# A change to a kernel

A Trainium2 kernel in raw Bass. Each change is traced through the code before it is run; then its result is given, and at the end why.

## The inputs

From the reference program:

~~~python
D_MODEL = 1024
BATCH = 1
SEQ = 512
DEPTH = 1
SSD_D_INNER = 1024
SSD_HEADDIM = 64
SSD_HEADS = SSD_D_INNER // SSD_HEADDIM
SSD_GROUPS = 2
SSD_HPG = SSD_HEADS // SSD_GROUPS
SSD_STATE = 128
CONV_WIDTH = 3
CHUNK = 128
SSD_CONV_DIM = SSD_D_INNER + 2 * SSD_GROUPS * SSD_STATE
MLA_HEADS = 16
QK_NOPE = 64
QK_ROPE = 32
V_HEAD = 64
Q_LORA = 384
KV_LORA = 256
Q_BLOCK = 128
ROPE_THETA = 10000.0
PEER_HEADS = 8
N_KEYS = 128
N_EXPERTS = N_KEYS * N_KEYS
KEY_HALF = 128
PEER_TOPK = 16
TOK_BLOCK = 128
EPS = 1e-6
IN_SIZES = (SSD_D_INNER, SSD_CONV_DIM, 2 * SSD_HEADS, Q_LORA, KV_LORA, QK_ROPE, 2 * D_MODEL)
IN_COLS = sum(IN_SIZES)
kernel_name = "hybrid_ssd_mla_peer_block"
_drawn_inputs = setup_inputs
def setup_inputs(seed: int = 0) -> dict:
    key = jax.random.key(seed)
    ks = jax.random.split(key, 32)
    f32 = jnp.float32
    nrm = lambda k, shape, scale: jax.random.normal(k, shape, f32) * scale
    gain = lambda k, n: 1.0 + 0.1 * jax.random.normal(k, (n,), f32)
    x = jax.random.normal(ks[0], (BATCH, SEQ, D_MODEL), f32)
    offsets = jax.random.randint(ks[1], (BATCH, 1), 0, 4096, dtype=jnp.int32)
    positions = offsets + jnp.arange(SEQ, dtype=jnp.int32)[None, :]
    dt_init_f = jnp.exp(jax.random.uniform(ks[6], (SSD_HEADS,), f32, math.log(1e-3), math.log(1e-1)))
    dt_init_b = jnp.exp(jax.random.uniform(ks[7], (SSD_HEADS,), f32, math.log(1e-3), math.log(1e-1)))
    inv_softplus = lambda t: t + jnp.log(-jnp.expm1(-t))
    return {
        "x": x,
        "positions": positions,
        "norm_mix_w": gain(ks[2], D_MODEL),
        "w_in": nrm(ks[3], (D_MODEL, IN_COLS), D_MODEL ** -0.5),
        "conv_w": nrm(ks[4], (CONV_WIDTH, SSD_CONV_DIM), CONV_WIDTH ** -0.5),
        "conv_b": nrm(ks[5], (SSD_CONV_DIM,), 0.02),
        "dt_bias_fwd": inv_softplus(dt_init_f),
        "dt_bias_bwd": inv_softplus(dt_init_b),
        "a_log_fwd": jnp.log(jax.random.uniform(ks[8], (SSD_HEADS,), f32, 1.0, 16.0)),
        "a_log_bwd": jnp.log(jax.random.uniform(ks[9], (SSD_HEADS,), f32, 1.0, 16.0)),
        "d_skip": gain(ks[10], SSD_HEADS),
        "ssd_norm_w": gain(ks[11], SSD_D_INNER),
        "q_a_norm_w": gain(ks[12], Q_LORA),
        "w_q_b": nrm(ks[13], (Q_LORA, MLA_HEADS * (QK_NOPE + QK_ROPE)), Q_LORA ** -0.5),
        "kv_a_norm_w": gain(ks[14], KV_LORA),
        "w_kv_b": nrm(ks[15], (KV_LORA, MLA_HEADS * (QK_NOPE + V_HEAD)), KV_LORA ** -0.5),
        "w_proj_ssd": nrm(ks[16], (SSD_D_INNER, D_MODEL), SSD_D_INNER ** -0.5),
        "w_proj_mla": nrm(ks[17], (MLA_HEADS * V_HEAD, D_MODEL), (MLA_HEADS * V_HEAD) ** -0.5),
        "w_out": nrm(ks[18], (D_MODEL, D_MODEL), D_MODEL ** -0.5),
        "norm_ffn_w": gain(ks[19], D_MODEL),
        "peer_w_q": nrm(ks[20], (D_MODEL, PEER_HEADS * 2 * KEY_HALF), D_MODEL ** -0.5),
        "peer_sub_keys": nrm(ks[21], (2, N_KEYS, KEY_HALF), KEY_HALF ** -0.5),
        "peer_u": nrm(ks[22], (N_EXPERTS, D_MODEL), D_MODEL ** -0.5),
        "peer_v": nrm(ks[23], (N_EXPERTS, D_MODEL), 0.5),
        "norm_final_w": gain(ks[24], D_MODEL),
    }
def setup_inputs(seed=0):
    import zlib
    import numpy as np
    out = dict(_drawn_inputs(seed))
    spreads = {}
    factors = {'q_a_norm_w': 3.229}
    for name, (base, spread) in spreads.items():
        noise = np.random.default_rng([zlib.crc32(name.encode()), seed]).standard_normal(out[name].shape)
        drawn = base * np.exp(spread * noise) if base else spread * noise
        out[name] = jnp.asarray(drawn.astype(out[name].dtype))
    for name, factor in factors.items():
        out[name] = (out[name] * factor).astype(out[name].dtype)
    return out
~~~

## The kernel

This version passes the check below. Parts that the changes do not touch are left out, as marked.

~~~python
import math
import numpy as np
import concourse.bass as bass
from concourse import mybir
F32 = mybir.dt.float32
F32R = mybir.dt.float32r
BF16 = mybir.dt.bfloat16
U32 = mybir.dt.uint32
I32 = mybir.dt.int32
ALU = mybir.AluOpType
ACT = mybir.ActivationFunctionType
AX_X = mybir.AxisListType.X
P = 128
EPS = 1e-6
CHUNK = 128
N_GROUPS = 2
HEADDIM = 64
QK_NOPE, QK_ROPE, V_HEAD = 64, 32, 64
QK = QK_NOPE + QK_ROPE
ROPE_THETA = 10000.0
# ... lines 21 to 26 stand in the diff
    def __init__(self, eng, sem):
        self.eng, self.sem, self.n, self.shift = eng, sem, 0, 0
    def did(self, ins):
        self.n += 1
        ins.then_inc(self.sem, 1)
        return self.n
    def wait(self, n=None):
        self.eng.wait_ge(self.sem, self.shift + (self.n if n is None else n))
# ... lines 35 to 47 stand in the diff
    D_INNER = ssd_norm_w.shape[0]
    HEADS = d_skip.shape[0]
    HPG = HEADS // N_GROUPS
    GD = D_INNER // N_GROUPS
    CONV_DIM = conv_b.shape[0]
    CT_N = CONV_DIM // P
    XS_CT = D_INNER // P
    Q_LORA, KV_LORA = q_a_norm_w.shape[0], kv_a_norm_w.shape[0]
    KQ, KKV = Q_LORA // P, KV_LORA // P
    A_HEADS = w_proj_mla.shape[0] // V_HEAD
# ... lines 58 to 61 left out
    P_HEADS = peer_w_q.shape[1] // (2 * P)
    N_I = peer_u.shape[0] // P
    SCALE = float(QK) ** -0.5
    assert S == 512 and D == 1024 and P_HEADS * TOPK == P and N_I == P and CHUNK == P
    def at(name, kb, shape, dt=F32):
        return nc.alloc_sbuf_tensor_at(name, shape, dt, offset=int((17 + kb) * KB))
    ident = at("ident", 0, [P, P])
# ... lines 69 to 71 left out
    iota = at("iota", 2, [P, P])
# ... lines 73 to 86 left out
    epsc = at("epsc", 10.75, [P, 4])
    rsum = at("rsum", 10.875, [P, 16])
    nmx = at("nmx", 10.9375, [P, 16])
    X = at("X", 12, [P, TT, D])
# ... lines 91 to 98 left out
    BT = at("BT", 140, [P, N_GROUPS, S])
# ... lines 100 to 127 left out
    QT = at("QT", 145, [P, 2, 2, S])
    KT = at("KT", 153, [P, 2, 2, S])
    Vt = at("Vt", 161, [P, 2, TT, 2, V_HEAD])
    Pr = at("Pr", 165, [P, 2, S])
    PT = at("PT", 169, [P, 2, TT, P])
    u2tok = at("u2tok", 108, [P, TT, D])
    rt = at("rt", 108, [P, 3, S])
    sc = at("sc", 124, [P, TT, 2 * P_HEADS, P])
    cur = at("cur", 156, [P, 2 * P_HEADS, P])
    pick = at("pick", 164, [P, 2 * P_HEADS, P])
    qT = at("qT", 172, [P, 2, S])
    cand = at("cand", 176, [P, P_HEADS, TOPK * TOPK])
    cand2 = at("cand2", 184, [P, P_HEADS, TOPK * TOPK])
    skraw = at("skraw", 192, [P, 2, P])
    skT = at("skT", 193, [P, 2, P])
    topv = at("topv", 194, [P, 2 * P_HEADS, TOPK])
    topi = at("topi", 195, [P, 2 * P_HEADS, TOPK], U32)
    topf = at("topf", 196, [P, 2 * P_HEADS, TOPK])
    best = at("best", 197, [P, P_HEADS, TOPK])
    bpos = at("bpos", 197.5, [P, P_HEADS, TOPK], U32)
    bab = at("bab", 198, [P, 2, P_HEADS, TOPK], U32)
# ... lines 149 to 174 stand in the diff
    def cols(w, lo, n):
        return w.rearrange("(k p) n -> p k n", p=P)[:, :, lo:lo + n]
    kvv = w_kv_b.rearrange("(k p) n -> p k n", p=P)
# ... lines 178 to 185 left out
    for j in range(2 * D // 256):
        chunks.append(("gate", j, cols(w_in, GATE0 + 256 * j, 256), KD, 256, "act"))
    for j in range(D // 256):
# ... lines 189 to 192 left out
    for j in range(D // 256):
        chunks.append(("pmla", j, cols(w_proj_mla, 256 * j, 256), KD, 256, "dve"))
    for j in range(D // 256):
# ... lines 196 to 198 left out
    NCH = len(chunks)
    first = {}
# ... lines 201 to 219 left out
    w_lo = sem("w_lo")
# ... lines 221 to 277 left out
    def act_turn(e, name, k, hi, col):
# ... lines 279 to 281 left out
        e.activation(hi, ps[:, ts_bank(n), :], ACT.Copy, scale=scale).then_inc(ts_hi, 1)
    def dve_turn(e, name, k, hi, lo, col):
# ... lines 284 to 286 left out
        e.scalar_tensor_tensor(out=lo, in0=ps[:, ts_bank(n), :], scalar=scale, in1=hi.bitcast(F32),
                               op0=ALU.mult, op1=ALU.subtract).then_inc(ts_lo, 1)
    def act_hi(e, c):
# ... lines 290 to 293 left out
        e.activation(part(wH, c), raw(c), ACT.Copy).then_inc(w_hi, 1)
    def dve_lo(e, c):
# ... lines 296 to 298 left out
        e.tensor_tensor(part(wL, c), raw(c), part(wH, c).bitcast(F32), ALU.subtract).then_inc(w_lo, 1)
    def pe_weights(e, c):
        e.wait_ge(w_lo, c + 1)
# ... lines 302 to 304 left out
    def product3(e, out_ap, pairs, first_mm=True, last_mm=True):
        n = 3 * len(pairs)
        i = 0
        for lh, ll, rh, rl in pairs:
            for a, b in ((lh, rh), (lh, rl), (ll, rh)):
                ins = e.matmul(out_ap, a, b, start=first_mm and i == 0, stop=last_mm and i == n - 1)
                i += 1
        return ins
    def pe_channels(e, c, hi, lo):
        pe_weights(e, c)
        wh, wl = part3(wH, c), part3(wL, c)
        for m in range(2):
            cs = slice(m * P, (m + 1) * P)
# ... lines 318 to 320 left out
    def pe_tokens(e, c, hi, lo):
# ... lines 322 to 324 left out
        for m in range(2):
            for h in range(2):
                ts = slice((2 * m + h) * P, (2 * m + h + 1) * P)
# ... lines 328 to 374 left out
    def over(ap, n):
        return ap.unsqueeze(2).broadcast_to([ap.shape[0], ap.shape[1], n])
# ... lines 377 to 388 left out
        for v, dst in ((dt_bias_fwd, dtb[:, 0:HEADS]), (dt_bias_bwd, dtb[:, HEADS:2 * HEADS]),
                       (a_log_fwd, aneg[:, 0:HEADS]), (a_log_bwd, aneg[:, HEADS:2 * HEADS]),
                       (d_skip, dsk[:]), (rope_inv, inv[:])):
# ... lines 392 to 436 left out
    def pe_front(e):
# ... lines 438 to 444 left out
        def turn_conv(ct):
            e.wait_ge(cact_done, ct + 1)
            wait_if(e, ct_out, ct - 1)
            src = cact[:, ct % 2, :] if ct < XS_CT else BT[:, ct - XS_CT, :]
# ... lines 449 to 475 left out
    def pe_ssd(e):
# ... lines 477 to 489 left out
        def rows(n):
            c, g, hf = n // 4, n // 2 % 2, n % 2
# ... lines 492 to 495 left out
            for d in range(2):
# ... lines 497 to 499 left out
                for h in range(4):
                    col = d * HEADS + g * HPG + hf * 4 + h
# ... lines 502 to 505 left out
        for n in range(4 * NSC):
            c, g, hf = n // 4, n // 2 % 2, n % 2
            tok = slice(c * P, (c + 1) * P)
# ... lines 509 to 679 left out
    def act_ssd(e):
        for n in range(4 * NSC):
# ... lines 682 to 684 left out
            for d in range(2):
                for h in range(4):
                    col = d * HEADS + g * HPG + hf * 4 + h
# ... lines 688 to 756 left out
    def dve_front(e, o):
# ... lines 758 to 779 left out
        o.did(e.scalar_tensor_tensor(out=trig[:, 3], in0=trig[:, 2], scalar=-1.0, in1=trig[:, 2], op0=ALU.mult, op1=ALU.max))
# ... lines 781 to 783 left out
        def conv_out(ct):
            e.wait_ge(ct_tr, ct + 1)
            dst = xtok[:, :, ct * P:(ct + 1) * P] if ct < XS_CT else Btok[:, :, (ct - XS_CT) * P:(ct - XS_CT + 1) * P]
            e.tensor_copy(dst, ps[:, 4 + ct % 2, :].rearrange("p (t n) -> p t n", t=TT)).then_inc(ct_out, 1)
        for c, (stage, j, *_) in enumerate(chunks[:first["pssd"]]):
# ... lines 789 to 846 left out
            if stage == "gate" and j == 2:
# ... lines 848 to 851 left out
                e.tensor_tensor(sdt[:, 5], ps[:, 6, 128:256].rearrange("p (t h) -> p t h", t=TT), sdt[:, 2],
                                ALU.subtract).then_inc(acs_out, 1)
# ... lines 854 to 863 left out
    def dve_ssd(e, o):
        e.wait_ge(gemm_done, 2 * first["pssd"])
        def fac(k, c, d):
            return over(sdt[:, k, c, d * HEADS:(d + 1) * HEADS], HD)
        for i in range(NSC - 1):
# ... lines 869 to 872 left out
            for d in range(2):
                c = i if d == 0 else NSC - 1 - i
                for g in range(N_GROUPS):
                    n = 4 * i + 2 * d + g
                    dst = prev[:, d, g, i, :]
                    if i == 0:
# ... lines 879 to 881 left out
                        e.tensor_copy(dst, ps[:, 6 + n % 2, :]).then_inc(st_out, 1)
# ... lines 883 to 887 left out
                    e.tensor_tensor(dst, ps[:, 6 + n % 2, :], dst, ALU.add).then_inc(st_out, 1)
        e.wait_ge(g_st[0], 16 * KD)
        e.wait_ge(g_st[1], 16 * KD)
        for n in range(4 * NSC):
            c, g, hf = n // 4, n // 2 % 2, n % 2
# ... lines 893 to 901 left out
            e.tensor_tensor(Mx[:, n % 2].rearrange("p d h n -> p (d h) n"), Lx[:, n % 2].rearrange("p d h n -> p (d h) n"),
                            CB[:, g, :].unsqueeze(1).broadcast_to([P, 8, P]), ALU.mult).then_inc(m_done, 1)
            if hf == 1:
# ... lines 905 to 913 left out
                o.wait()
# ... lines 915 to 940 left out
    def dve_attention(e, o):
# ... lines 942 to 945 left out
        o.wait()
        def rotate(u):
# ... lines 948 to 959 left out
            e.tensor_tensor(x1, rtmp[:, 0], rtmp[:, 1], ALU.subtract).then_inc(qrot_done, 1)
            e.tensor_tensor(x2, rtmp[:, 2], rtmp[:, 3], ALU.add).then_inc(qrot_done, 1)
# ... lines 962 to 975 left out
        def row_max(n):
            e.wait_ge(s_mm, n + 1)
            wait_if(e, e_done, n - 3)
            e.tensor_reduce(nmx[:, n % 4:n % 4 + 1], ps[:, 4 + n % 2, :], AX_X, ALU.max, negate=True).then_inc(mx_done, 1)
# ... lines 980 to 995 left out
    def dve_merge(e):
        for k in range(KD):
            dve_turn(e, "ym", k, actH[:, k, :], actL[:, k, :], None)
        for c in range(first["pmla"], first["out"]):
            if c > first["pmla"]:
                dve_lo(e, c + 1)
            for m in range(2):
# ... lines 1003 to 1007 left out
                e.tensor_tensor(mtmp[:, i % 2, :], mtmp[:, i % 2, :], mS[:, ct, :], ALU.add).then_inc(m_sum, 1)
                e.wait_ge(m_hi, ct + 1)
                e.tensor_tensor(mL[:, ct, :], mtmp[:, i % 2, :], mH[:, ct, :].bitcast(F32), ALU.subtract).then_inc(m_lo, 1)
        for c in range(first["out"], first["pq"]):
            dve_lo(e, c + 1)
            j = c - first["out"]
            for m in range(2):
                e.wait_ge(gemm_done, 2 * c + m + 1)
                dst = X[:, 2 * m:2 * m + 2, j * 256:(j + 1) * 256]
                e.tensor_tensor(dst, bank_tokens(c, m), dst, ALU.add).then_inc(out_dve, 1)
# ... lines 1018 to 1020 left out
    sc_mm = sem("sc_mm")
    sc_out = sem("sc_out")
    g_shift, g_exp = sem("g_shift"), sem("g_exp")
    r_done, r_tr, r_out = sem("r_done"), sem("r_tr"), sem("r_out")
    oh_done = sem("oh_done")
    gq_mm = sem("gq_mm")
# ... lines 1027 to 1033 stand in the diff
    t_hi = sem("t_hi")
    t_lo = sem("t_lo")
    h_mm = sem("h_mm")
    h_gelu = sem("h_gelu")
    w_mul = sem("w_mul")
    wt_hi = sem("wt_hi")
    wt_lo = sem("wt_lo")
    vt_hi = sem("vt_hi")
    vt_lo = sem("vt_lo")
    o_mm = sem("o_mm")
    o_add = sem("o_add")
    f_sq, f_rt, f_out, f_st = sem("f_sq"), sem("f_rt"), sem("f_out"), sem("f_st")
    NPQ = first["pq"]
    E_TILES = peer_u.shape[0] // P
    NITER = E_TILES // (2 * GRP)
    QPB = TB // 4
    def pe_routing(e):
# ... lines 1051 to 1054 left out
        for i in range(2):
            ins = e.transpose(ps[:, 6, i * P:(i + 1) * P], skraw[:, i, :], ident[:])
        ins.then_inc(sk_tr, 1)
        e.wait_ge(ts_lo, TS["u2"] + KD)
        def scores(c, m):
            s = 2 * (c - NPQ) + m
            e.wait_ge(out_act, taken[c][1] - 1 + m)
            wait_if(e, sc_out, s - 1)
# ... lines 1063 to 1067 left out
        for c in range(NPQ, NCH):
            pe_channels(e, c, actH[:], actL[:])
            if c > NPQ:
                scores(c - 1, 0)
# ... lines 1072 to 1083 stand in the diff
            wait_if(e, h_sq, t)
            if t == 0:
                e.wait_ge(ts_tr, TS["ym"] + KD)
            e.activation(u2tok[:, t, :], X[:, t, :], ACT.Square, accum_out=stat[:, t:t + 1]).then_inc(h_sq, 1)
        e.wait_ge(h_sq, TT)
        e.activation(stat[:, 4:8], stat[:, 0:4], ACT.Sqrt, bias=epsc[:, 0:1], scale=1.0 / D).then_inc(h_rt, 1)
        for k in range(KD):
            act_turn(e, "u2", k, actH[:, k, :], V_FFN)
        for c in range(NPQ, NCH):
            act_hi(e, c + 1)
            for m in range(2):
                e.wait_ge(gemm_done, 2 * c + m + 1)
# ... lines 1096 to 1104 stand in the diff
        for t in range(TT):
            e.tensor_scalar(u2tok[:, t, :], X[:, t, :], stat[:, 8 + t:9 + t], None, ALU.mult).then_inc(u2_tok, 1)
        for k in range(KD):
# ... lines 1108 to 1110 left out
        def scores_out(s):
            e.wait_ge(sc_mm, s + 1)
            e.tensor_copy(sc[:, :, s, :], ps[:, 4 + s % 2, :].rearrange("p (t n) -> p t n", t=TT)).then_inc(sc_out, 1)
        for c in range(NPQ, NCH):
            dve_lo(e, c + 1)
            if c > NPQ:
                scores_out(2 * (c - NPQ) - 2)
                scores_out(2 * (c - NPQ) - 1)
# ... lines 1119 to 1337 stand in the diff
            e.wait_ge(f_st, 16 * TT)
        @block.gpsimd
        def _(e):
# ... lines 1341 to 1352 stand in the diff
            pe_ssd(e)
            e.wait_ge(ys_tok, 2 * NSC)
            for k in range(KD):
                pe_turn(e, "ys", k, lambda t: ztok[:, t, k * P:(k + 1) * P])
            e.wait_ge(ts_lo, TS["ys"] + KD)
            for c in range(first["pssd"], first["q"]):
                pe_channels(e, c, actH[:], actL[:])
# ... lines 1360 to 1373 stand in the diff
            act_front(e, o)
            act_ssd(e)
            act_pssd(e)
# ... lines 1377 to 1388 stand in the diff
                e.wait_ge(f_sq, t + 1)
                e.activation(stat[:, 4 + t:5 + t], stat[:, t:t + 1], ACT.Sqrt, bias=epsc[:, 0:1], scale=1.0 / D
                             ).then_inc(f_rt, 1)
        @block.vector
        def _(e):
            o = Ordered(e, dvo)
            dve_front(e, o)
            dve_ssd(e, o)
            dve_pssd(e)
# ... lines 1398 to 1411 stand in the diff
                o.then(e.reciprocal(stat[:, 8 + t:9 + t], stat[:, 4 + t:5 + t]))
                e.scalar_tensor_tensor(out=ost[:, t, :], in0=X[:, t, :], scalar=stat[:, 8 + t:9 + t], in1=wfin[:],
                                       op0=ALU.mult, op1=ALU.mult).then_inc(f_out, 1)
_INS = ["x", "positions", "norm_mix_w", "w_in", "conv_w", "conv_b", "dt_bias_fwd", "dt_bias_bwd", "a_log_fwd",
        "a_log_bwd", "d_skip", "ssd_norm_w", "q_a_norm_w", "w_q_b", "kv_a_norm_w", "w_kv_b", "w_proj_ssd",
        "w_proj_mla", "w_out", "norm_ffn_w", "peer_w_q", "peer_sub_keys", "peer_u", "peer_v", "norm_final_w"]
def kernel(**inputs):
    import concourse.bacc as bacc
    from concourse.bass_utils import run_bass_kernel_spmd
    nc = bacc.Bacc("TRN2", target_bir_lowering=False, num_devices=1)
    arrays = {f"in_{n}": np.ascontiguousarray(inputs[n]) for n in _INS}
    exps = np.arange(0, QK_ROPE, 2, dtype=np.float32) / np.float32(QK_ROPE)
    arrays["in_rope_inv"] = (np.float32(1.0) / np.float32(ROPE_THETA) ** exps).astype(np.float32)
    args = [nc.dram_tensor(k, a.shape, mybir.dt.from_np(a.dtype), kind="ExternalInput").ap() for k, a in arrays.items()]
    shape = arrays["in_x"].shape
# ... lines 1427 to 1432 stand in the diff
~~~

## The check

Each version is built for the chip and then run in the instruction-level simulator with its race detector on. The run must end, and the outputs must be finite and agree with the reference within bounds. A version can fail by a data race, a semaphore race, a deadlock, NaN or inf, wrong values, a read of memory that it has not written, or a refusal by the build. The simulator fills memory that was never written with NaN and refuses most reads of bytes that still belong to an earlier tile. The race detector takes semaphore waits and drains, with what follows from them, as order. Queue order serves between TensorE's matmuls and transposes, except in the row-tile case below; on another engine it does not order a compute instruction's write after an earlier compute instruction's read, whatever the distance. It also counts as data races, when nothing orders them, two engines on one PSUM bank and 32-partition quadrant, reads included; two matmuls from different row tiles of one tiling mode into one bank and quadrant; and two Pool instructions in which different Q7 cores both read or both write the same 16 partitions, the cores being counted from each operand's start partition. A wait on an engine's compute instruction covers its earlier compute instructions. Most reads of SBUF or PSUM bytes last written under another tensor's name are refused, padding included.

## Change 1, to the kernel above

~~~diff
--- before.py
+++ after.py
@@ -21,6 +21,7 @@
 TOPK = 16
 NEG = -3.0e38
 MASKED = -1e30
+ROUTE_US = 46.0
 TWO_PI = 2.0 * math.pi
 KB = 1024
 class Ordered:
@@ -35,13 +36,18 @@
     def then(self, ins):
         self.did(ins)
         self.wait()
+    def again(self, turns, first, per):
+        self.shift = (turns - first) * per
+    def over(self, extra, per):
+        self.n += (extra - 1) * per
+        self.shift = 0
 def wait_if(eng, sem, value):
     if not isinstance(value, int) or value > 0:
         eng.wait_ge(sem, value)
 def block_kernel(nc, x, positions, norm_mix_w, w_in, conv_w, conv_b, dt_bias_fwd, dt_bias_bwd,
                  a_log_fwd, a_log_bwd, d_skip, ssd_norm_w, q_a_norm_w, w_q_b, kv_a_norm_w, w_kv_b,
                  w_proj_ssd, w_proj_mla, w_out, norm_ffn_w, peer_w_q, peer_sub_keys, peer_u, peer_v,
-                 norm_final_w, rope_inv, out, gates_dram, G_dram):
+                 norm_final_w, rope_inv, out, gates_dram, G_dram, act_dram):
     _, S, D = x.shape
     TT = S // P
     KD = D // P
@@ -149,26 +155,30 @@
     babf = at("babf", 199, [P, 2, P_HEADS, TOPK])
     gate = at("gate", 200, [P, 2, P_HEADS, TOPK])
     gsum = at("gsum", 201, [P, 2, P_HEADS])
-    R3 = at("R3", 201.25, [P, 2, 3, P_HEADS * TOPK])
+    R3 = at("R3", 201.25, [P, 3, P_HEADS * TOPK])
+    scur = at("scur", 114, [P, 2 * P_HEADS, P])
+    ghi = at("ghi", 122, [P, S], F32R)
+    glo = at("glo", 202.75, [P, S], F32R)
     TB = 32
     NTB = S // TB
-    Gst = at("Gst", 60, [P, 2, N_I, TB])
-    oneI = at("oneI", 92, [P, 2, 4, P])
-    oneJ = at("oneJ", 96, [P, 2, 4, P])
+    Gst = at("Gst", 124, [P, 2, N_I, TB])
+    oneI = at("oneI", 156, [P, 2, 2, 4, P], F32R)
+    oneJ = at("oneJ", 164, [P, 2, 4, P], F32R)
     GRP = 4
     Uraw = at("Uraw", 60, [P, 4, D])
-    Vraw = at("Vraw", 76, [P, 4, D])
-    UTh = at("UTh", 92, [P, 2, KD, P], F32R)
-    UTl = at("UTl", 100, [P, 2, KD, P], F32R)
-    Vh = at("Vh", 108, [P, 5, D], F32R)
-    Vl = at("Vl", 128, [P, 5, D], F32R)
-    Wh = at("Wh", 148, [P, 5, S], F32R)
-    Wl = at("Wl", 158, [P, 5, S], F32R)
-    ga = at("ga", 168, [P, 2, S])
-    Wf = at("Wf", 172, [P, 2, S])
-    Gt = at("Gt", 176, [P, 2, NTB, GRP, TB])
+    UTh = at("UTh", 76, [P, 2, KD, P], F32R)
+    UTl = at("UTl", 84, [P, 2, KD, P], F32R)
+    ga = at("ga", 92, [P, 4, S])
+    Vh = [at("Vh0", 100, [P, GRP, D], F32R), at("Vh1", 28, [P, GRP, D], F32R)]
+    Vl = [at("Vl0", 116, [P, GRP, D], F32R), at("Vl1", 44, [P, GRP, D], F32R)]
+    Wh = [at("Wh0", 132, [P, GRP, S], F32R), at("Wh1", 60, [P, GRP, S], F32R)]
+    Wl = [at("Wl0", 140, [P, GRP, S], F32R), at("Wl1", 68, [P, GRP, S], F32R)]
+    Vraw = at("Vraw", 148, [P, 4, D])
+    hid = at("hid", 164, [P, 4, S])
+    Gt = at("Gt", 172, [P, 2, NTB, GRP, TB])
+    Wf = at("Wf", 188, [P, 2, S])
     wfin = at("wfin", 192, [P, D])
-    ost = at("ost", 60, [P, TT, D])
+    ost = at("ost", 76, [P, TT, D])
     def sem(name):
         return nc.alloc_semaphore(name)
     ps = nc.alloc_psum_tensor("ps", [P, 8, 512], F32)
@@ -1027,7 +1037,9 @@
     gq_out = sem("gq_out")
     gb_st = [sem(f"gb_st{s}") for s in range(2)]
     u_in = [sem(f"u_in{s}") for s in range(4)]
+    ga_st = [sem(f"ga_st{s}") for s in range(4)]
     v_in = [sem(f"v_in{s}") for s in range(4)]
+    hid_in = [sem(f"hid_in{s}") for s in range(4)]
     gt_in = [sem(f"gt_in{s}") for s in range(2)]
     wf_in = sem("wf_in")
     t_mm = sem("t_mm")
@@ -1072,12 +1084,6 @@
                 scores(c - 1, 1)
         scores(NCH - 1, 0)
         scores(NCH - 1, 1)
-        for t in range(TT):
-            e.wait_ge(r_done, 3 * (t + 1))
-            wait_if(e, r_out, t)
-            for r in range(3):
-                ins = e.transpose(ps[:, 6, r * P:(r + 1) * P], R3[:, t % 2, r, :], ident[:])
-            ins.then_inc(r_tr, 1)
     def act_routing(e):
         for t in range(TT):
             e.wait_ge(out_dve, taken[NPQ - 1][1])
@@ -1096,9 +1102,6 @@
                 if c > NPQ:
                     e.wait_ge(sc_mm, 2 * (c - NPQ) + m - 1)
                 e.activation(qT[:, m, :], bank(c, m), ACT.Copy).then_inc(out_act, 1)
-        for t in range(TT):
-            e.wait_ge(g_shift, t + 1)
-            e.activation(gate[:, 1], gate[:, 0], ACT.Exp).then_inc(g_exp, 1)
     def dve_routing(e, o):
         e.wait_ge(h_rt, 1)
         o.then(e.reciprocal(stat[:, 8:12], stat[:, 4:8]))
@@ -1119,219 +1122,239 @@
         scores_out(2 * P_HEADS - 2)
         scores_out(2 * P_HEADS - 1)
         e.wait_ge(sc_out, 2 * P_HEADS)
-        def top16(n, src, rest, vals, idx):
+    def route(e, o, t):
+        def top16(n, src, rest, vals, idx, cost):
             for s in range(n):
                 o.did(e.max(vals(s, 0), src(s)))
+                yield cost
             o.wait()
             for s in range(n):
                 o.did(e.max_index(idx(s, 0), vals(s, 0), src(s)))
+                yield cost
                 o.did(e.match_replace(rest(s), vals(s, 0), src(s), NEG))
+                yield cost
             o.wait()
             for s in range(n):
                 o.did(e.max(vals(s, 8), rest(s)))
+                yield cost
             o.wait()
             for s in range(n):
                 o.did(e.max_index(idx(s, 8), vals(s, 8), rest(s)))
+                yield cost
             o.wait()
         H8 = P_HEADS
-        for t in range(TT):
-            top16(2 * H8, lambda s: sc[:, t, s, :], lambda s: cur[:, s, :],
-                  lambda s, k: topv[:, s, k:k + 8], lambda s, k: topi[:, s, k:k + 8])
-            o.did(e.tensor_copy(topf[:], topi[:]))
-            tv = topv[:].rearrange("p (h i) k -> p h i k", i=2)
-            tf = topf[:].rearrange("p (h i) k -> p h i k", i=2)
-            grid = [P, H8, TOPK, TOPK]
-            o.then(e.tensor_tensor(cand[:].rearrange("p h (a b) -> p h a b", a=TOPK),
-                                   tv[:, :, 0, :].unsqueeze(3).broadcast_to(grid),
-                                   tv[:, :, 1, :].unsqueeze(2).broadcast_to(grid), ALU.add))
-            top16(H8, lambda s: cand[:, s, :], lambda s: cand2[:, s, :],
-                  lambda s, k: best[:, s, k:k + 8], lambda s, k: bpos[:, s, k:k + 8])
-            e.tensor_tensor(gate[:, 0], best[:], best[:, :, 0:1].broadcast_to([P, H8, TOPK]), ALU.subtract
-                            ).then_inc(g_shift, 1)
-            o.did(e.tensor_scalar(bab[:, 0], bpos[:], 4, None, ALU.logical_shift_right))
-            o.then(e.tensor_scalar(bab[:, 1], bpos[:], TOPK - 1, None, ALU.bitwise_and))
-            o.then(e.tensor_copy(babf[:], bab[:]))
-            k16 = iota[:, 0:TOPK].unsqueeze(1).unsqueeze(1).broadcast_to(grid)
-            picks = (cur, pick)
-            if t >= 2:
-                e.wait_ge(r_tr, t - 1)
-            for i in range(2):
-                eq = picks[i][:].rearrange("p s (r k) -> p (s r) k", k=TOPK).rearrange("p (h r) k -> p h r k", h=H8)
-                o.then(e.tensor_tensor(eq, babf[:, i].unsqueeze(3).broadcast_to(grid), k16, ALU.is_equal))
-                o.then(e.tensor_tensor(eq, eq, tf[:, :, i, :].unsqueeze(2).broadcast_to(grid), ALU.mult))
-                e.tensor_reduce(R3[:, t % 2, i, :].rearrange("p (h r) -> p h r", h=H8), eq, AX_X, ALU.add).then_inc(r_done, 1)
-            e.wait_ge(g_exp, t + 1)
-            o.then(e.tensor_reduce(gsum[:, 0], gate[:, 1], AX_X, ALU.add))
-            o.then(e.reciprocal(gsum[:, 1], gsum[:, 0]))
-            e.tensor_tensor(R3[:, t % 2, 2, :].rearrange("p (h r) -> p h r", h=H8), gate[:, 1],
-                            gsum[:, 1].unsqueeze(2).broadcast_to([P, H8, TOPK]), ALU.mult).then_inc(r_done, 1)
-            e.wait_ge(r_done, 3 * (t + 1))
-            e.wait_ge(r_tr, t + 1)
-            e.tensor_copy(rt[:, :, t * P:(t + 1) * P], ps[:, 6, 0:3 * P].rearrange("p (r n) -> p r n", r=3)
-                          ).then_inc(r_out, 1)
-    def dve_onehots(e, b2):
-        for q in range(2 * QPB):
-            n = b2 * 2 * QPB + q
-            wait_if(e, gq_mm, n - 1)
-            for r in range(4):
-                tok = n * 4 + r
-                col = [rt[:, k, bass.ds(tok, 1)] for k in range(3)]
-                e.tensor_scalar(oneI[:, q % 2, r, :], iota[:], col[0], col[2], ALU.is_equal, ALU.mult)
-                ins = e.tensor_scalar(oneJ[:, q % 2, r, :], iota[:], col[1], None, ALU.is_equal)
-            ins.then_inc(oh_done, 1)
-    def pe_gates(e, b2):
-        for q in range(2 * QPB):
-            n = b2 * 2 * QPB + q
-            e.wait_ge(oh_done, n + 1)
-            wait_if(e, gq_out, n - 3)
-            for r in range(4):
-                ins = e.matmul(ps[:, q % 4, r * P:(r + 1) * P], oneJ[:, q % 2, r, :], oneI[:, q % 2, r, :],
-                               start=True, stop=True)
-            ins.then_inc(gq_mm, 1)
-    def act_gates(e, b2):
-        for q in range(2 * QPB):
-            n = b2 * 2 * QPB + q
-            s, qq = q // QPB, q % QPB
-            if qq == 0:
-                wait_if(e, gb_st[s], 16 * b2)
-            e.wait_ge(gq_mm, n + 1)
-            e.activation(Gst[:, s, :, 4 * qq:4 * qq + 4].rearrange("p i t -> p t i"),
-                         ps[:, q % 4, :].rearrange("p (t i) -> p t i", t=4), ACT.Copy).then_inc(gq_out, 1)
-    def sp_gates(e, b2):
+        o.then(e.tensor_copy(scur[:], sc[:, bass.ds(t, 1)].rearrange("p a s n -> p (a s) n")))
+        yield 1.2
+        yield from top16(2 * H8, lambda s: scur[:, s, :], lambda s: cur[:, s, :],
+                         lambda s, k: topv[:, s, k:k + 8], lambda s, k: topi[:, s, k:k + 8], 0.2)
+        o.did(e.tensor_copy(topf[:], topi[:]))
+        yield 0.3
+        tv = topv[:].rearrange("p (h i) k -> p h i k", i=2)
+        tf = topf[:].rearrange("p (h i) k -> p h i k", i=2)
+        grid = [P, H8, TOPK, TOPK]
+        o.then(e.tensor_tensor(cand[:].rearrange("p h (a b) -> p h a b", a=TOPK),
+                               tv[:, :, 0, :].unsqueeze(3).broadcast_to(grid),
+                               tv[:, :, 1, :].unsqueeze(2).broadcast_to(grid), ALU.add))
+        yield 2.2
+        yield from top16(H8, lambda s: cand[:, s, :], lambda s: cand2[:, s, :],
+                         lambda s, k: best[:, s, k:k + 8], lambda s, k: bpos[:, s, k:k + 8], 0.33)
+        e.tensor_tensor(gate[:, 0], best[:], best[:, :, 0:1].broadcast_to([P, H8, TOPK]), ALU.subtract
+                        ).then_inc(g_shift, 1)
+        o.did(e.tensor_scalar(bab[:, 0], bpos[:], 4, None, ALU.logical_shift_right))
+        o.then(e.tensor_scalar(bab[:, 1], bpos[:], TOPK - 1, None, ALU.bitwise_and))
+        o.then(e.tensor_copy(babf[:], bab[:]))
+        yield 0.8
+        k16 = iota[:, 0:TOPK].unsqueeze(1).unsqueeze(1).broadcast_to(grid)
+        wait_if(e, r_tr, t)
+        for i in range(2):
+            eq = (cur, pick)[i][:].rearrange("p s (r k) -> p (s r) k", k=TOPK).rearrange("p (h r) k -> p h r k", h=H8)
+            o.then(e.tensor_tensor(eq, babf[:, i].unsqueeze(3).broadcast_to(grid), k16, ALU.is_equal))
+            yield 2.2
+            o.then(e.tensor_tensor(eq, eq, tf[:, :, i, :].unsqueeze(2).broadcast_to(grid), ALU.mult))
+            yield 2.2
+            e.tensor_reduce(R3[:, i, :].rearrange("p (h r) -> p h r", h=H8), eq, AX_X, ALU.add).then_inc(r_done, 1)
+            yield 2.2
+        e.wait_ge(g_exp, t + 1)
+        o.then(e.tensor_reduce(gsum[:, 0], gate[:, 1], AX_X, ALU.add))
+        o.then(e.reciprocal(gsum[:, 1], gsum[:, 0]))
+        e.tensor_tensor(R3[:, 2, :].rearrange("p (h r) -> p h r", h=H8), gate[:, 1],
+                        gsum[:, 1].unsqueeze(2).broadcast_to([P, H8, TOPK]), ALU.mult).then_inc(r_done, 1)
+        yield 0.6
+    def pe_route(e, t):
+        e.wait_ge(r_done, 3 * t + 3)
+        wait_if(e, r_out, t)
+        for r in range(3):
+            ins = e.transpose(ps[:, 6, r * P:(r + 1) * P], R3[:, r, :], ident[:])
+        ins.then_inc(r_tr, 1)
+    def act_route(e, t):
+        e.wait_ge(g_shift, t + 1)
+        e.activation(gate[:, 1], gate[:, 0], ACT.Exp).then_inc(g_exp, 1)
+    def dve_route_out(e, t):
+        e.wait_ge(r_tr, t + 1)
+        e.tensor_copy(rt[:, :, bass.ds(t * P, P)], ps[:, 6, 0:3 * P].rearrange("p (r n) -> p r n", r=3)
+                      ).then_inc(r_out, 1)
+    def dve_onehots(e, b2, q):
+        n = b2 * 2 * QPB + q
+        wait_if(e, gq_mm, n - 1)
+        for r in range(4):
+            tok = bass.ds(n * 4 + r, 1)
+            e.tensor_scalar(oneI[:, q % 2, 0, r, :], iota[:], rt[:, 0, tok], ghi[:, tok].bitcast(F32),
+                            ALU.is_equal, ALU.mult)
+            e.tensor_scalar(oneI[:, q % 2, 1, r, :], iota[:], rt[:, 0, tok], glo[:, tok].bitcast(F32),
+                            ALU.is_equal, ALU.mult)
+            ins = e.tensor_scalar(oneJ[:, q % 2, r, :], iota[:], rt[:, 1, tok], None, ALU.is_equal)
+        ins.then_inc(oh_done, 1)
+    def pe_gates(e, b2, q):
+        n = b2 * 2 * QPB + q
+        e.wait_ge(oh_done, n + 1)
+        wait_if(e, gq_out, n - 1)
+        for r in range(4):
+            for k in range(2):
+                ins = e.matmul(ps[:, 6 + q % 2, r * P:(r + 1) * P], oneJ[:, q % 2, r, :], oneI[:, q % 2, k, r, :],
+                               start=k == 0, stop=k == 1)
+        ins.then_inc(gq_mm, 1)
+    def act_gates(e, b2, q):
+        n = b2 * 2 * QPB + q
+        s, qq = q // QPB, q % QPB
+        if qq == 0:
+            wait_if(e, gb_st[s], 16 * b2)
+        e.wait_ge(gq_mm, n + 1)
+        e.activation(Gst[:, s, :, 4 * qq:4 * qq + 4].rearrange("p i t -> p t i"),
+                     ps[:, 6 + q % 2, :].rearrange("p (t i) -> p t i", t=4), ACT.Copy).then_inc(gq_out, 1)
+    def pool_gates(e, b2):
         for s in range(2):
             e.wait_ge(gq_out, b2 * 2 * QPB + (s + 1) * QPB)
             e.dma_start(G_dram[bass.ds(b2 * 2 + s, 1)].rearrange("b j i t -> j (b i t)"),
                         Gst[:, s].rearrange("p i t -> p (i t)")).then_inc(gb_st[s], 16)
-    def vw_slot(x):
-        return x // GRP % 2 if x % GRP == 0 else x % GRP + 1
-    def vw_free(e, E, x):
-        if x % GRP == 0:
-            wait_if(e, o_mm, 2 * E - 8)
-        else:
-            wait_if(e, o_mm, 2 * (E - x % GRP))
-    def sp_experts(e, it):
-        for x in range(8):
-            E = it * 8 + x
-            wait_if(e, t_mm, 2 * E - 6)
-            e.dma_start(Uraw[:, x % 4, :], peer_u[bass.ds(E * P, P), :]).then_inc(u_in[x % 4], 16)
-    def pool_experts(e, it):
-        for x in range(8):
-            E = it * 8 + x
-            if x % GRP == 0:
-                wait_if(e, w_mul, E - GRP)
-                e.dma_start(Gt[:, x // GRP].rearrange("p b i t -> p b (i t)"),
-                            G_dram[:, :, bass.ds(E, GRP), :].rearrange("b j i t -> j b (i t)")).then_inc(gt_in[x // GRP], 16)
-            wait_if(e, vt_lo, E - 3)
-            e.dma_start(Vraw[:, x % 4, :], peer_v[bass.ds(E * P, P), :]).then_inc(v_in[x % 4], 16)
-    def landed(e, sems, E, x):
-        n = len(sems)
-        it, xx = (E - x % 8) * (16 // n), x % 8
-        e.wait_ge(sems[xx % n], it + 16 * (xx // n + 1))
+    def in_slot(e, sems, E, x):
+        e.wait_ge(sems[x], 4 * E + 16 - 4 * x)
     def pe_turn_u(e, E, x):
-        landed(e, u_in, E, x)
+        in_slot(e, u_in, E, x)
         wait_if(e, t_lo, 2 * E - 2)
         for hf in range(2):
             for k in range(4):
                 ins = e.transpose(ps[:, 2 + 2 * (x % 2) + hf, k * P:(k + 1) * P],
-                                  Uraw[:, x % 4, (4 * hf + k) * P:(4 * hf + k + 1) * P], ident[:])
+                                  Uraw[:, x, (4 * hf + k) * P:(4 * hf + k + 1) * P], ident[:])
             ins.then_inc(t_mm, 1)
-    def pe_hidden(e, E, x):
+    def pe_hidden(e, E, x, turn=True):
         e.wait_ge(t_lo, 2 * E + 2)
         wait_if(e, h_gelu, E - 1)
         product3(e, ps[:, x % 2, :], [(UTh[:, x % 2, k, :], UTl[:, x % 2, k, :], actH[:, k, :], actL[:, k, :])
                                       for k in range(KD)]).then_inc(h_mm, 1)
-    def pe_outputs(e, E, x):
-        e.wait_ge(wt_lo, E)
-        e.wait_ge(vt_lo, E)
-        sl = [vw_slot((x - GRP + k) % 8) for k in range(GRP)]
-        for b in range(2 * TT):
-            t, hf = b // 2, b % 2
-            wait_if(e, o_add, 2 * E - 8 + b - 1)
-            ts, cs = slice(t * P, (t + 1) * P), slice(hf * 512, (hf + 1) * 512)
-            product3(e, ps[:, 6 + b % 2, :], [(Wh[:, s, ts], Wl[:, s, ts], Vh[:, s, cs], Vl[:, s, cs]) for s in sl]
-                     ).then_inc(o_mm, 1)
-    def pe_step(e, E, x, last=False):
-        pe_hidden(e, E, x)
-        if not (last and x % 8 >= 6):
-            pe_turn_u(e, E + 2, (x + 2) % 8)
-        if x % GRP == 0 and not (isinstance(E, int) and E == 0):
-            pe_outputs(e, E, x % 8)
+        if turn:
+            pe_turn_u(e, E + 2, (x + 2) % 4)
     def act_turn_u(e, E, x):
         wait_if(e, h_mm, E - 1)
         for hf in range(2):
             e.wait_ge(t_mm, 2 * E + hf + 1)
             e.activation(UTh[:, x % 2, 4 * hf:4 * hf + 4, :], ps[:, 2 + 2 * (x % 2) + hf, :].rearrange("p (k n) -> p k n", k=4),
                          ACT.Copy).then_inc(t_hi, 1)
-    def act_step(e, E, x, last=False):
-        x8 = x % 8
+    def act_hidden(e, E, x, turn=True):
         e.wait_ge(h_mm, E + 1)
-        wait_if(e, w_mul, E - 1)
-        e.activation(ga[:, x % 2, :], ps[:, x % 2, :], ACT.Gelu).then_inc(h_gelu, 1)
-        if not (last and x8 >= 6):
-            act_turn_u(e, E + 2, (x + 2) % 8)
-        vw_free(e, E, x8)
-        e.wait_ge(w_mul, E + 1)
-        e.activation(Wh[:, vw_slot(x8), :], Wf[:, x % 2, :], ACT.Copy).then_inc(wt_hi, 1)
-        landed(e, v_in, E, x)
-        e.activation(Vh[:, vw_slot(x8), :], Vraw[:, x % 4, :], ACT.Copy).then_inc(vt_hi, 1)
+        if not (isinstance(E, int) and E < 4):
+            e.wait_ge(ga_st[x], 4 * E - 4 * x)
+        e.activation(ga[:, x, :], ps[:, x % 2, :], ACT.Gelu).then_inc(h_gelu, 1)
+        if turn:
+            act_turn_u(e, E + 2, (x + 2) % 4)
     def dve_turn_u(e, E, x):
         for hf in range(2):
             e.wait_ge(t_hi, 2 * E + hf + 1)
             e.tensor_tensor(UTl[:, x % 2, 4 * hf:4 * hf + 4, :],
                             ps[:, 2 + 2 * (x % 2) + hf, :].rearrange("p (k n) -> p k n", k=4),
                             UTh[:, x % 2, 4 * hf:4 * hf + 4, :].bitcast(F32), ALU.subtract).then_inc(t_lo, 1)
-    def dve_add_outputs(e, E):
+    def dve_hidden(e, E, x, turn=True):
+        if turn:
+            dve_turn_u(e, E + 2, (x + 2) % 4)
+    def sp_load_u(e, E, x):
+        e.dma_start(Uraw[:, x, :], peer_u[bass.ds(E * P, P), :]).then_inc(u_in[x], 16)
+    def sp_hidden(e, E, x, load=True):
+        e.wait_ge(h_gelu, E + 1)
+        e.dma_start(act_dram[bass.ds(E, 1)].rearrange("a j t -> j (a t)"), ga[:, x, :]).then_inc(ga_st[x], 16)
+        if load:
+            e.wait_ge(t_mm, 2 * E + 6)
+            sp_load_u(e, E + 6, (x + 2) % 4)
+    R_TILES, L_TILES, G_TILES = 12, 4, 8
+    R_END = TT * R_TILES
+    G0 = R_END + L_TILES
+    G_END = G0 + (NTB // 2) * G_TILES
+    assert G_END + 2 <= E_TILES and R_TILES % 4 == L_TILES % 4 == G_TILES % 4 == 0
+    def sp_second(e, E, x):
+        g = x // GRP
+        if x % GRP == 0:
+            wait_if(e, w_mul, E - GRP)
+            e.dma_start(Gt[:, g].rearrange("p b i t -> p b (i t)"),
+                        G_dram[:, :, bass.ds(E, GRP), :].rearrange("b j i t -> j b (i t)")).then_inc(gt_in[g], 16)
+        wait_if(e, w_mul, E - 3)
+        e.dma_start(hid[:, x % 4, :], act_dram[bass.ds(E, 1)].rearrange("a j t -> j (a t)")).then_inc(hid_in[x % 4], 16)
+    def pool_second(e, E, x):
+        wait_if(e, vt_lo, E - 3)
+        e.dma_start(Vraw[:, x % 4, :], peer_v[bass.ds(E * P, P), :]).then_inc(v_in[x % 4], 16)
+    def act_second(e, E, x):
+        g, k = x // GRP, x % GRP
+        in_slot(e, v_in, E, x % 4)
+        wait_if(e, o_mm, 2 * (E - k) - 8)
+        e.activation(Vh[g][:, k, :], Vraw[:, x % 4, :], ACT.Copy).then_inc(vt_hi, 1)
+        e.wait_ge(w_mul, E + 1)
+        e.activation(Wh[g][:, k, :], Wf[:, x % 2, :], ACT.Copy).then_inc(wt_hi, 1)
+    def dve_second(e, E, x):
+        g, k = x // GRP, x % GRP
+        if k == 0:
+            e.wait_ge(gt_in[g], 2 * (E - x) + 16)
+        in_slot(e, hid_in, E, x % 4)
+        wait_if(e, wt_lo, E - 1)
+        e.tensor_tensor(Wf[:, x % 2, :].rearrange("p (b t) -> p b t", b=NTB),
+                        hid[:, x % 4, :].rearrange("p (b t) -> p b t", b=NTB), Gt[:, g, :, k, :], ALU.mult
+                        ).then_inc(w_mul, 1)
+        e.wait_ge(vt_hi, E + 1)
+        e.tensor_tensor(Vl[g][:, k, :], Vraw[:, x % 4, :], Vh[g][:, k, :].bitcast(F32), ALU.subtract
+                        ).then_inc(vt_lo, 1)
+        e.wait_ge(wt_hi, E + 1)
+        e.tensor_tensor(Wl[g][:, k, :], Wf[:, x % 2, :], Wh[g][:, k, :].bitcast(F32), ALU.subtract
+                        ).then_inc(wt_lo, 1)
+        for b in (2 * k - 2, 2 * k - 1):
+            dve_add_output(e, 2 * (E - k) - 8 + b, b % 8)
+    def dve_add_output(e, n, b):
+        if isinstance(n, int) and n < 0:
+            return
+        t, hf = b // 2, b % 2
+        e.wait_ge(o_mm, n + 1)
+        dst = X[:, t, hf * 512:(hf + 1) * 512]
+        e.tensor_tensor(dst, ps[:, b, :], dst, ALU.add).then_inc(o_add, 1)
+    def pe_second(e, E, g):
+        e.wait_ge(wt_lo, E + GRP)
+        e.wait_ge(vt_lo, E + GRP)
         for b in range(2 * TT):
             t, hf = b // 2, b % 2
-            e.wait_ge(o_mm, 2 * E - 8 + b + 1)
-            dst = X[:, t, hf * 512:(hf + 1) * 512]
-            e.tensor_tensor(dst, ps[:, 6 + b % 2, :], dst, ALU.add).then_inc(o_add, 1)
-    def dve_step(e, E, x, last=False):
-        x8 = x % 8
-        if x8 % GRP == 0:
-            landed(e, gt_in_by_tile, E, x)
-        e.wait_ge(h_gelu, E + 1)
-        wait_if(e, wt_lo, E - 1)
-        e.tensor_tensor(Wf[:, x % 2, :].rearrange("p (b t) -> p b t", b=NTB), ga[:, x % 2, :].rearrange("p (b t) -> p b t", b=NTB),
-                        Gt[:, x8 // GRP, :, x8 % GRP, :], ALU.mult).then_inc(w_mul, 1)
-        if not (last and x8 >= 6):
-            dve_turn_u(e, E + 2, (x + 2) % 8)
-        e.wait_ge(wt_hi, E + 1)
-        e.tensor_tensor(Wl[:, vw_slot(x8), :], Wf[:, x % 2, :], Wh[:, vw_slot(x8), :].bitcast(F32), ALU.subtract
-                        ).then_inc(wt_lo, 1)
-        e.wait_ge(vt_hi, E + 1)
-        e.tensor_tensor(Vl[:, vw_slot(x8), :], Vraw[:, x % 4, :], Vh[:, vw_slot(x8), :].bitcast(F32), ALU.subtract
-                        ).then_inc(vt_lo, 1)
-        if x8 % GRP == 0 and not (isinstance(E, int) and E == 0):
-            dve_add_outputs(e, E)
-    class _ByTile:
-        def __len__(self):
-            return 8
-        def __getitem__(self, x):
-            return gt_in[x // GRP]
-    gt_in_by_tile = _ByTile()
-    def steps(e, step):
-        step(e, 0, 0)
-        step(e, 1, 1)
-        for x in range(2, 10):
+            wait_if(e, o_add, 2 * E + b - 7)
+            ts, cs = slice(t * P, (t + 1) * P), slice(hf * 512, (hf + 1) * 512)
+            product3(e, ps[:, b, :], [(Wh[g][:, k, ts], Wl[g][:, k, ts], Vh[g][:, k, cs], Vl[g][:, k, cs])
+                                      for k in range(GRP)]).then_inc(o_mm, 1)
+    def two_groups(e, step):
+        for x in range(8):
             step(e, x, x)
-        with e.Fori(1, NITER - 1) as it:
-            for x in range(2, 10):
+        with e.Fori(1, NITER) as it:
+            for x in range(8):
                 step(e, it * 8 + x, x)
-        for x in range(2, 8):
-            step(e, (NITER - 1) * 8 + x, x, last=True)
     with nc.Block() as block:
         @block.sync
         def _(e):
             sp_front(e)
-            sp_gates(e, 0)
-            with e.Fori(1, NTB // 2) as b2:
-                sp_gates(e, b2)
+            e.wait_ge(w_lo, NCH)
+            for E in range(4):
+                sp_load_u(e, E, E)
+            e.wait_ge(t_mm, 4)
+            sp_load_u(e, 4, 0)
+            sp_load_u(e, 5, 1)
+            with e.Fori(0, (E_TILES - 8) // 4) as i:
+                for x in range(4):
+                    sp_hidden(e, i * 4 + x, x)
+            for E in range(E_TILES - 8, E_TILES):
+                sp_hidden(e, E, E % 4, load=E + 6 < E_TILES)
+            for x in range(4):
+                e.wait_ge(ga_st[x], 4 * E_TILES)
             e.wait_ge(gb_st[0], 16 * NTB // 2)
             e.wait_ge(gb_st[1], 16 * NTB // 2)
-            sp_experts(e, 0)
-            with e.Fori(1, NITER) as it:
-                sp_experts(e, it)
+            two_groups(e, sp_second)
             for t in range(TT):
                 e.wait_ge(f_out, t + 1)
                 e.dma_start(out[0, t * P:(t + 1) * P, :], ost[:, t, :]).then_inc(f_st, 16)
@@ -1341,12 +1364,13 @@
             pool_front(e)
             e.wait_ge(v_done, NU)
             e.dma_start(skraw[:], peer_sub_keys.rearrange("i n d -> n i d")).then_inc(sk_in, 16)
+            pool_gates(e, 0)
+            with e.Fori(1, NTB // 2) as b2:
+                pool_gates(e, b2)
             e.wait_ge(gb_st[0], 16 * NTB // 2)
             e.wait_ge(gb_st[1], 16 * NTB // 2)
             e.dma_start(wfin[:], norm_final_w.rearrange("(a n) -> a n", a=1).broadcast_to([P, D])).then_inc(wf_in, 16)
-            pool_experts(e, 0)
-            with e.Fori(1, NITER) as it:
-                pool_experts(e, it)
+            two_groups(e, pool_second)
         @block.tensor
         def _(e):
             pe_front(e)
@@ -1360,14 +1384,31 @@
             pe_attention(e)
             pe_merge(e)
             pe_routing(e)
-            pe_gates(e, 0)
-            with e.Fori(1, NTB // 2) as b2:
-                pe_gates(e, b2)
-            e.wait_ge(gq_out, S // 4)
             pe_turn_u(e, 0, 0)
             pe_turn_u(e, 1, 1)
-            steps(e, pe_step)
-            pe_outputs(e, E_TILES, 0)
+            for x in range(R_TILES):
+                pe_hidden(e, x, x % 4)
+            with e.Fori(1, TT) as t:
+                for x in range(R_TILES):
+                    pe_hidden(e, t * R_TILES + x, x % 4)
+                    if x == 1:
+                        pe_route(e, t - 1)
+            for E in range(R_END, G0):
+                pe_hidden(e, E, E % 4)
+                if E == R_END + 1:
+                    pe_route(e, TT - 1)
+            def beside_gates(b2):
+                for x in range(G_TILES):
+                    pe_hidden(e, b2 * G_TILES + G0 + x, x % 4)
+                    pe_gates(e, b2, 2 * x)
+                    pe_gates(e, b2, 2 * x + 1)
+            beside_gates(0)
+            with e.Fori(1, NTB // 2) as b2:
+                beside_gates(b2)
+            for E in range(G_END, E_TILES):
+                pe_hidden(e, E, E % 4, turn=E + 2 < E_TILES)
+            e.wait_ge(h_gelu, E_TILES)
+            two_groups(e, lambda e, E, x: pe_second(e, E, x // GRP) if x % GRP == 0 else None)
         @block.scalar
         def _(e):
             o = Ordered(e, aco)
@@ -1377,12 +1418,30 @@
             act_attention(e)
             act_merge(e)
             act_routing(e)
-            act_gates(e, 0)
-            with e.Fori(1, NTB // 2) as b2:
-                act_gates(e, b2)
             act_turn_u(e, 0, 0)
             act_turn_u(e, 1, 1)
-            steps(e, act_step)
+            def beside_routing(t):
+                for x in range(R_TILES):
+                    act_hidden(e, t * R_TILES + x, x % 4)
+                    if x == R_TILES - 2:
+                        act_route(e, t)
+            beside_routing(0)
+            with e.Fori(1, TT) as t:
+                beside_routing(t)
+            for E in range(R_END, G0):
+                act_hidden(e, E, E % 4)
+            def beside_gates(b2):
+                for x in range(G_TILES):
+                    act_hidden(e, b2 * G_TILES + G0 + x, x % 4)
+                    act_gates(e, b2, 2 * x)
+                    act_gates(e, b2, 2 * x + 1)
+            beside_gates(0)
+            with e.Fori(1, NTB // 2) as b2:
+                beside_gates(b2)
+            for E in range(G_END, E_TILES):
+                act_hidden(e, E, E % 4, turn=E + 2 < E_TILES)
+            two_groups(e, act_second)
+            e.wait_ge(o_mm, 2 * E_TILES)
             for t in range(TT):
                 e.wait_ge(o_add, 2 * E_TILES - 8 + 2 * (t + 1))
                 e.activation(ost[:, t, :], X[:, t, :], ACT.Square, accum_out=stat[:, t:t + 1]).then_inc(f_sq, 1)
@@ -1398,14 +1457,45 @@
             dve_attention(e, o)
             dve_merge(e)
             dve_routing(e, o)
-            e.wait_ge(r_out, TT)
-            dve_onehots(e, 0)
-            with e.Fori(1, NTB // 2) as b2:
-                dve_onehots(e, b2)
             dve_turn_u(e, 0, 0)
             dve_turn_u(e, 1, 1)
-            steps(e, dve_step)
-            dve_add_outputs(e, E_TILES)
+            def beside_routing(t):
+                pieces = route(e, o, t)
+                for x in range(R_TILES):
+                    dve_hidden(e, t * R_TILES + x, x % 4)
+                    if x == 2 and not (isinstance(t, int) and t == 0):
+                        dve_route_out(e, t - 1)
+                    spent = 0.0
+                    for cost in pieces:
+                        spent += cost
+                        if spent > ROUTE_US / R_TILES and x < R_TILES - 1:
+                            break
+            o_before = o.n
+            beside_routing(0)
+            per = o.n - o_before
+            with e.Fori(1, TT) as t:
+                o.again(t, 1, per)
+                beside_routing(t)
+            o.over(TT - 1, per)
+            for E in range(R_END, G0):
+                dve_hidden(e, E, E % 4)
+            dve_route_out(e, TT - 1)
+            e.wait_ge(r_out, TT)
+            o.then(e.tensor_copy(ghi[:], rt[:, 2, :]))
+            o.then(e.tensor_tensor(glo[:], rt[:, 2, :], ghi[:].bitcast(F32), ALU.subtract))
+            def beside_gates(b2):
+                for x in range(G_TILES):
+                    dve_onehots(e, b2, 2 * x)
+                    dve_hidden(e, b2 * G_TILES + G0 + x, x % 4)
+                    dve_onehots(e, b2, 2 * x + 1)
+            beside_gates(0)
+            with e.Fori(1, NTB // 2) as b2:
+                beside_gates(b2)
+            for E in range(G_END, E_TILES):
+                dve_hidden(e, E, E % 4, turn=E + 2 < E_TILES)
+            two_groups(e, dve_second)
+            for n in range(2 * E_TILES - 10, 2 * E_TILES):
+                dve_add_output(e, n, n % 8)
             e.wait_ge(wf_in, 16)
             for t in range(TT):
                 e.wait_ge(f_rt, t + 1)
@@ -1427,6 +1517,7 @@
     out = nc.dram_tensor("out_0", shape, F32, kind="ExternalOutput").ap()
     gates_dram = nc.dram_tensor("gates_dram", (2 * shape[2] // P, P, shape[1]), F32, kind="Internal").ap()
     G_dram = nc.dram_tensor("G_dram", (shape[1] // 32, P, P, 32), F32, kind="Internal").ap()
-    block_kernel(nc, *args, out, gates_dram, G_dram)
+    act_dram = nc.dram_tensor("act_dram", (arrays["in_peer_u"].shape[0] // P, P, shape[1]), F32, kind="Internal").ap()
+    block_kernel(nc, *args, out, gates_dram, G_dram, act_dram)
     r = run_bass_kernel_spmd(nc, [arrays], core_ids=[0])
     return r.results[0]["out_0"]
~~~

### Trace

1. Hunks in order.
- Constants and `Ordered.again/over`: the counter of `dvo` inside a register loop. `act_dram` is a new argument.
- SBUF map: R3 is single-buffered; `scur` 114, `ghi` 122 and `glo` 202.75 are new. Gst moves to 124, oneI to 156, oneJ to 164; UTh/UTl/ga are at 76/84/92; Vh, Vl, Wh and Wl become pairs; Vraw 148, hid 164, Gt 172, Wf 188, ost 76.
- Semaphores `ga_st` and `hid_in` are added.
- `pe_routing` loses its R3 transposes and their waits; `act_routing` loses the Exp loop; `dve_routing` loses the routing loop.
- `route` becomes a generator; `pe_route`, `act_route` and `dve_route_out` are new. Gates use banks 6 and 7 with hi/lo one-hots.
- The expert code splits into a hidden pass (banks 0-1 and 2-5) stored to `act_dram`, and a second pass (all 8 banks).
- Block bodies: sync loads U after `w_lo`; gate stores go to the Pool queue; PE, ACT and DVE run U turns directly after routing scores.
- The host allocates `act_dram`.

2. Space, in per-partition KiB. R3 is 3*128*4 = 1.5, so 201.25 to 202.75. `glo` is 2, ending at 204.75, plus 17 = 221.75 of 224. Gst is 2*128*32*4 = 32, so 124-156; oneI 8, so 156-164; oneJ 4, to 168. Vh0 100-116, Vl0 116-132, Wh0 132-140, Wl0 140-148, Vraw 148-164, hid 164-172, Gt 172-188, Wf 188-192, wfin 192-196. Within each phase these are disjoint.

3. `Ordered` in the loop: the first trip of `beside_routing(0)` measures `per`; in the Fori, shift = (t-1)*per and the counter continues from the traced trip. After it, `over(3, per)` adds 2*per to the one trip traced. Wait values match increments. The generator is exhausted at x = 11, since the break needs `x < R_TILES - 1`. Closed.

4. Hidden counts. `in_slot` waits 4E+16-4x: E=0,x=0 gives 16; E=5,x=1 gives 32; E=127,x=3 gives 512 = 16*32. `ga_st[x]` waits 4E-4x: E=4 gives 16. Sync reloads Uraw for E+6 after `t_mm` 2E+6; the last reader of that slot is tile E+2, whose count ends at 2E+6. All meet.

5. First trip of the turns, at the point where blocks were removed. PE ends `pe_routing` with `scores(NCH - 1, 0)` and `scores(NCH - 1, 1)`. There are 8 query chunks, so these are s = 14 and s = 15. The DVE evacuates with `e.wait_ge(sc_mm, s + 1)` and a `tensor_copy` from `ps[:, 4 + s % 2, :]`: bank 4 for s=14, bank 5 for s=15, all 128 partitions.
Before the change PE then waited `r_done`, which the DVE raised after all score copies, and later `gq_out`. Both waits have gone from this place.

6. Now PE goes straight to `pe_turn_u(e, 0, 0)` and `pe_turn_u(e, 1, 1)`. For x=0 the banks are 2 and 3. For x=1 they are `2 + 2 * (x % 2) + hf` = 4 and 5.
Does a wait in `pe_turn_u` cover the DVE copies? `wait_if(e, t_lo, 2 * E - 2)` is 0 at E=1, so no wait is issued. The remaining one is `in_slot(e, u_in, 1, 1)`, `u_in[1]` at 16.

7. Could `u_in[1]` imply the copies? Sync issues that load after `e.wait_ge(w_lo, NCH)`. `w_lo` rises in `dve_lo`, and chunk NCH-1's increment must precede the last product, because `pe_weights` waits `w_lo` at c+1. The DVE issues it in the loop trip c = NCH-2, before `scores_out(12)` to `scores_out(15)`. So `u_in` carries nothing about the last two copies.

8. Could an omitted line order them? Lines 1063-1067 stand inside `scores` or between it and the chunk loop, so before or with the matmul of s. The copy of s=15 waits `sc_mm` 16, raised by that very PE work, so nothing issued up to it can wait for the copy. After it, `pe_turn_u` is printed in full. The wait seen in `scores`, `sc_out` at s-1 = 14, covers only s up to 13. Bank 5 is therefore written by PE transposes with nothing after the read of s=15; bank 4 likewise has no printed order against the read of s=14.
The Trainium skill's PSUM page says that a TensorE write and a VectorE read in one bank and quadrant must be semaphore-guarded, as the hardware does not arbitrate. Here the transpose also overwrites the scores being read. This is a finding: an unordered PSUM pair.

9. Banks 2 and 3 for tile 0: chunk outputs are read by ACT, and `scores` waits `out_act` before its product. The `bank()` mapping is left out. `pe_hidden(0)` into bank 0 waits `t_lo` 2, raised by the DVE after the score copies, too late for tile 1's turn at step 6.

10. New SBUF overlays. Uraw at 60 follows `w_lo` NCH; the addresses of the weight buffers are left out, so this remains unsettled. `scur` over u2tok is written after `sc_out` 16, hence after `sc_mm`, which covers the earlier PE transposes of u2tok. `rt` is written after `r_tr`. Gst over `sc` is written by ACT after `gq_mm`, which follows `oh_done`, which the DVE issues after all routing. Closed.

11. Routing across engines. R3 is rewritten after `wait_if(e, r_tr, t)`; PE writes bank 6 after `r_out` t; ACT's Exp waits `g_shift`, whose DVE instruction follows the previous trip's reads of `gate[:, 1]`. Gates: bank 6 + q%2 is reused after `gq_out` n-1, the right count for two banks. The first gate block follows `oh_done`, after `r_out` TT. Closed.

12. Second pass. PE waits `o_add` 2E+b-7, the add of the same bank one group before: E=4,b=0 needs 1. DVE adds at k=0 take banks 6 and 7 of the earlier group; the tail runs n = 246 to 255. Vh1 at 28-44 is written by ACT after it has waited every `h_mm`, so PE's hidden reads are done. Vraw and hid loads follow both `gb_st` totals, hence the one-hot reads. Closed.

13. Weighing: the one firm fault is at the handover from scores to the first U turns. TensorE transposes tile 1 into banks 4 and 5 while VectorE's copies of scores 14 and 15 are unordered with them. It needs no particular schedule to be unordered, and it comes before the gates and the second pass. The forecast is a data race on PSUM, bank 5 certainly and bank 4 too by the printed lines.

Verdict before the run: it fails with a data race (chance of passing: 5 in 100).

### Result

The version failed with a data race.

~~~text
PsumBankConflict: PSUM bank conflict (core 0): DVE READ(ps) and the earlier PE WRITE(ps) both use PSUM bank 4, partitions 0-31, and nothing orders them: the earlier instruction is PE instruction #4593 and engine DVE is only synchronized with PE instructions through #4578.
Prior Instruction I-6056 :  PE Matmult out=[dt.float32@ps_set+2304:[[4096, 128], [1, 128]]] in=[dt.float32@ident_49_set:[[128, 128], [1, 128]], dt.float32@Uraw_140_set+1280:[[4096, 128], [1, 128]]] start_tensor_calc=True stop_tensor_calc=True is_transpose=True tile_size=(128, 128) tile_position=(0, 0) 
Current Instruction I-12675 : DVE TensorCopy wait:S[sc_mm]>=15 out=[dt.float32@sc_116_set+1792:[[8192, 128], [2048, 4], [1, 128]]] in=[dt.float32@ps_set+2048:[[4096, 128], [1, 512]]]  update:S[sc_out]++1
  Fil
~~~

## Trying a fix

Steps 6 to 8 found this. The DVE read waiting `sc_mm>=15` is the copy of score 14 (`sc` offset 1792 = 14*128); the PE write at `ps` 2304 is bank 4, k=2 of `pe_turn_u(e, 1, 1)`. That turn needs `sc_out` 16, which also covers bank 5.

~~~diff
--- before.py
+++ after.py
@@ -1386,4 +1386,5 @@
             pe_routing(e)
             pe_turn_u(e, 0, 0)
+            e.wait_ge(sc_out, 2 * P_HEADS)
             pe_turn_u(e, 1, 1)
             for x in range(R_TILES):
~~~

`sc_out` reaches 16 only after the copies of scores 14 and 15, so both banks are free before tile 1. The DVE finishes those copies without needing any U turn, so no cycle arises. Later turns are guarded by `t_lo`. The residual risk is a fault that this early stop hid, in the register loops, the gate blocks or the second pass, or in an overlay on left-out buffers; the printed counts recount correctly. Chance of passing: 81 in 100.

The patched version passed the check.

The run confirms that the `sc_out` wait clears the check in the simulator; the patched version was not run on a chip. It cures the fault: PE now really waits for the readers. It gives up only the overlap of tile 1's turn with those copies, and holds bank 4 for one copy more than that bank needs, since `sc_out` 15 covers score 14. A wait before tile 0 would also do, holding that turn too.

## Why change 1 failed

Before the change, the per-`t` loop in `pe_routing` held `e.wait_ge(r_done, 3 * (t + 1))`. VectorE raised `r_done` only after all sixteen score copies, so that wait protected the handover. The check's bank rule decides, and the Trainium skill's PSUM page states it too: engines on one bank and quadrant must be semaphore-guarded. A chip is exposed to a collision or overwritten scores; likely, not run.

The trace in hindsight. Steps 5 to 8 decided it: the last two copies, the banks of tile 1's turn, the missing `t_lo` wait and the unhelpful `u_in`. The result confirms bank 4 with s = 14. Bank 5 with s = 15 has the same gap by the code, but the message does not name it; the added wait covers both.

Step 8 met left-out lines inside `scores` and argued that they cannot wait for a later copy; this holds. Steps 9 and 10 left the `bank()` mapping and the weight-buffer addresses open; the patched version passed, so the check found no fault there in the simulator.

To carry over. When a block is removed between two users of the same PSUM banks, list the waits it held, then check that the first new access to each bank, where first-trip waits vanish, is still ordered, by a wait or a chain of waits, after the last access of another engine to the same bank and quadrant, reads included.
